# A change to a kernel

A Trainium2 kernel in raw Bass. Each change is traced through the code before it is run; then its result is given, and at the end why.

## The inputs

From the reference program:

~~~python
D_MODEL = 1024
BATCH = 1
SEQ = 1024
DEPTH = 1
CHUNK = 64
HEAD_DIM = 64
N_BRANCH = 4
BRANCH_WIDTH = D_MODEL // N_BRANCH
CONV_WIDTH = 3
SC_WIDTH = BRANCH_WIDTH
SB_HEADS = BRANCH_WIDTH // HEAD_DIM
SB_WIDTH = SB_HEADS * HEAD_DIM
SB_BLOCK = 128
RW_HEADS = BRANCH_WIDTH // HEAD_DIM
RW_WIDTH = RW_HEADS * HEAD_DIM
RW_DECAY_LORA = 64
RW_A_LORA = 64
RW_GATE_LORA = 128
RW_GN_EPS = 64e-5
RW_DECAY_SCALE = math.exp(-0.5)
SG_GROUPS = 4
SG_WIDTH = BRANCH_WIDTH
SG_GROUP_WIDTH = SG_WIDTH // SG_GROUPS
SG_CHUNK = 128
D_FF = ((8 * D_MODEL // 3 + 127) // 128) * 128
RMS_EPS = 1e-6
LN_EPS = 1e-5
SC_OFF = 0
SB_OFF = SC_OFF + 3 * SC_WIDTH
RW_OFF = SB_OFF + 3 * SB_WIDTH
RW_COLS = 3 * RW_WIDTH + RW_DECAY_LORA + RW_A_LORA + RW_GATE_LORA
SG_OFF = RW_OFF + RW_COLS
GATE_OFF = SG_OFF + 2 * SG_WIDTH
IN_COLS = GATE_OFF + N_BRANCH * D_MODEL
D_MIX = D_MODEL
A_HEAD_DIM = 64
A_HEADS = (D_MIX // 2) // A_HEAD_DIM
A_WIDTH = A_HEADS * A_HEAD_DIM
BLOCK = 128
B_HEADS = 8
def setup_inputs(seed=0):
    out = dict(first_inputs(seed))
    for name, value in second_inputs(seed + 1).items():
        if name != "x":
            out[name + "_2"] = value
    return out
def setup_inputs(seed=0):
    import zlib
    import numpy as np
    out = dict(_drawn_inputs(seed))
    spreads = {}
    factors = {'gate_b': 3.707,
     'rw_w2': 4.082,
     'rw_a0': 7.69,
     'rw_k_k': 8.0,
     'rw_k_a': 6.841,
     'rw_gn_g': 7.526,
     'rw_gn_b': 8.0,
     'sg_ln_g': 8.0,
     'sg_ln_b': 8.0,
     'sg_b': 6.434,
     'ffn_norm_g': 2.807,
     'rel_bias_2': 8.0,
     'norm_gain_2': 6.438,
     'a_q_gain_2': 8.0,
     'a_k_gain_2': 8.0,
     'q_c_gain_2': 8.0,
     'kv_c_gain_2': 8.0,
     'qn_gain_2': 8.0,
     'qr_gain_2': 8.0,
     'kn_gain_2': 8.0,
     'kr_gain_2': 8.0}
    for name, (base, spread) in spreads.items():
        noise = np.random.default_rng([zlib.crc32(name.encode()), seed]).standard_normal(out[name].shape)
        drawn = base * np.exp(spread * noise) if base else spread * noise
        out[name] = jnp.asarray(drawn.astype(out[name].dtype))
    for name, factor in factors.items():
        out[name] = (out[name] * factor).astype(out[name].dtype)
    return out
~~~

## The kernel

This version passes the check below. Parts that the changes do not touch are left out, as marked.

~~~python
import math
from contextlib import ExitStack
import numpy as np
import concourse.bass as bass
from concourse import mybir
P = 128
T = 1024
D = 1024
KT = D // P
HALF = 512
NB = T // P
BW = 256
# ... lines 13 to 49 left out
T_BR = 56
# ... lines 51 to 60 left out
P_BR = 56
P_WO = P_BR + 32
# ... lines 63 to 76 left out
def outs_through(t):
    if t < T_BR:
        return t + 1
    if t < T_WO:
        return P_BR + MERGE_ORDER.index((t - T_BR, 3)) + 1
# ... lines 82 to 95 left out
    return P_OUT + (t - T_OUT + 1)
def ffn_block(t):
    n = t - T_FFN
    if n < 4:
        f, u = 0, (0, 3, 4, 5)[n]
    else:
        f, u = 1 + (n - 4) // 6, (n - 4) % 6
        if f == FT // 2:
            u += 1
    if u in (1, 2):
        return "down", 2 * (f - 1), u - 1
    j = 2 * f + (u > 3)
    return "up", P * j + (P * FT if u in (3, 5) else 0)
def block_dmas(t):
    if T_BR <= t < T_WO or t == T_IN2 + IN2_ORDER.index(19) or t == T_UQ:
        return 4
    return 2 if t in (T_UKV, T_UQ + 1) else 1
def loaded_value(t):
    return 16 * sum(block_dmas(s) for s in range(t % 2, t + 1, 2))
def block_columns(t):
    return 768 if T_UQ <= t < T_OUT else 1024
def frees_before(p):
    if p < P_RW:
        return min(p, P_GATE) // 2
    return P_GATE // 2 + (p - P_RW) // 2
EARLY = 1
# ... lines 122 to 128 stand in the diff
    "w_split", "prm_clear", "prm_in", "rel_in", "par_in", "h_ready", "x_out", "gate_ready",
    "y_split", "p_ready", "bias_rows", "bias_out", "at_s", "q_split", "kv_split", "pos_in",
    "at_pt_copied0", "at_pt_copied1", "out_taken", "consts", "wsg_copied", "wsg_ready", "masks", "rk_m", "rk_p", "rk_lv",
    "merge_add", "quads", "causal", "square", "square_used", "col_t", "cols", "x_t",
    "v_turned", "v_taken", "sg_normed", "sg_mixed", "sg_done", "sb_z", "sb_pt_copied",
    "sb_cut", "sb_pt", "sb_y_free", "sb_y", "sb_run",
    "rk_z", "rk_th", "rk_lora", "rk_sig", "rk_kk1", "rk_square", "rk_ss", "rk_max", "rk_rinv", "rk_cum",
    "rk_exp", "rk_bonus", "rk_bonus_p", "rk_vb", "rk_prep", "rk_xg", "rk_mats", "rk_mats_taken",
    "rk_m_p", "rk_x", "rk_x_added", "rk_tok_t", "rk_tok0", "rk_tok1", "rk_diag", "rk_post", "rk_post0",
    "rk_post1", "rk_chain", "rk_local", "rk_state", "rk_y", "rk_y_sb", "rk_yc", "rk_yc_sb", "rk_yc_sq", "rk_var",
    "rk_var_ln", "rk_rstd", "rk_g", "rk_y_done",
    "g_split", "h_split", "bias_p", "n2_sq", "n2_ss", "n2_q", "at_z", "at_o_taken", "at_o",
    "at_p", "at_pt", "at_root", "at_half_gated", "rot", "sines",
    "hn_sq", "hn_ss", "rot_used", "rope_mid", "hn_rt", "mix_high", "c_high", "tiles",
    "out_t", "w_high", "root", "high", "x_turned", "tok_root", "x_scaled", "sc_done", "sg_var", "sg_root",
    "sb_e", "sb_p", "c_first", "silu", "g_raw", "g_high", "angles", "x_normed", "p_free0", "p_free1",
    "x_acc", "scaled", "m_split", "conv_mid", "n2_rt", "mix_split", "w_loaded0", "w_loaded1", "x_in0", "x_in1",
    "gate_stored0", "gate_stored1", "gate_in0", "gate_in1", "gate_in2", "gate_in3", "x_back0",
    "x_back1", "table_in0", "table_in1", "table_in2", "stored0", "stored1", "pool_own", "act_own", "dve_own",
)
def hybrid_layers(nc, x, mix_norm_g, w_in, gate_b, sc_conv_w, sc_out, sb_out, rw_mu, rw_w0, rw_w2,
                  rw_a0, rw_a2, rw_g2, rw_k_k, rw_k_a, rw_r_k, rw_gn_g, rw_gn_b, rw_out, sg_ln_g,
                  sg_ln_b, sg_w, sg_b, sg_out, w_o, ffn_norm_g, w_up, ffn_conv_w, w_down,
                  final_norm_g, positions_2, rel_bias_2, norm_gain_2, w_in_2, a_q_gain_2,
                  a_k_gain_2, q_c_gain_2, w_uq_2, kv_c_gain_2, w_ukv_2, qn_gain_2, qr_gain_2,
                  kn_gain_2, kr_gain_2, w_out_2, bucket_table, rope_freq, out):
# ... lines 155 to 157 left out
    with ExitStack() as ctx:
        base = [-(-nc.sbuf_base // 32) * 32]
        def at(name, shape, dtype, offset):
            return nc.alloc_sbuf_tensor_at(name, shape, dtype, offset=offset)
# ... lines 162 to 191 left out
        X0 = base[0]
        x_t = at("x_t", [P, KT, T], F32, X0)
        W0 = X0 + 32768
# ... lines 195 to 197 left out
        H0 = W0 + 24576
        h_hi = at("h_hi", [P, KT, T], FR, H0)
        h_lo = at("h_lo", [P, KT, T], FR, H0 + 32768)
        A0 = H0 + 65536
        K = 1024
# ... lines 203 to 217 left out
        zr = at("zr", [P, 8, T], F32, X0)
# ... lines 219 to 226 left out
        sb_sig = at("sb_sig", [P, 2, 2, T], F32, X0)
        sb_keep = at("sb_keep", [P, 2, T], F32, X0 + 16 * K)
        sb_run = at("sb_run", [P, 2, T], F32, X0 + 24 * K)
# ... lines 230 to 238 left out
        tok = [NB, P]
        blocks = [2, NB, C]
        a_tok = [at(f"a_tok{ft}", [P] + tok, F32, H0 + o * K) for ft, o in enumerate((0, 52))]
        b_tok = [at(f"b_tok{ft}", [P] + tok, F32, H0 + o * K) for ft, o in enumerate((4, 56))]
        k_tok = [at(f"k_tok{ft}", [P] + tok, F32, H0 + o * K) for ft, o in enumerate((8, 60))]
        v_tok = [at(f"v_tok{ft}", [P] + tok, F32, o) for ft, o in enumerate((H0 + 12 * K, A0 + 28 * K))]
        m_t = at("m_t", [P] + blocks, F32, H0 + 16 * K)
        inv = at("inv", [P] + blocks, F32, H0 + 20 * K)
        m_lv = [at(f"m_lv{z}", [P] + blocks, F32, H0 + (24 + 4 * z) * K) for z in range(2)]
        m_p = at("m_p", [P] + blocks, F32, H0 + 32 * K)
        inv_t = [at(f"inv_t{ft}", [P] + blocks, F32, o) for ft, o in enumerate((H0 + 36 * K, A0 + 16 * K))]
        n_t = [at(f"n_t{ft}", [P] + blocks, F32, o) for ft, o in enumerate((H0 + 40 * K, A0 + 20 * K))]
        rk_t = [at(f"rk_t{ft}", [P] + blocks, F32, o) for ft, o in enumerate((H0 + 44 * K, X0 + 16 * K))]
        rb_t = [at(f"rb_t{ft}", [P] + blocks, F32, o) for ft, o in enumerate((H0 + 48 * K, A0 + 32 * K))]
        nv = [at(f"nv{ft}", [P] + blocks, F32, A0 + o * K) for ft, o in enumerate((36, 52))]
        xa = [at(f"xa{ft}", [P] + blocks, F32, A0 + o * K) for ft, o in enumerate((48, 64))]
        xnv = [at(f"xnv{ft}", [P] + blocks, F32, X0 + o * K) for ft, o in enumerate((8, 12))]
        s_step = [at(f"s_step{ft}", [P, 2, NB, C], F32, A0 + o * K) for ft, o in enumerate((56, 60))]
        s_all = at("s_all", [P, NCH, 2, C], F32, H0 + 24 * K)
        y_sb = [zr[:, ft, :] for ft in range(2)]
        yc = [zr[:, 2 + ft, :] for ft in range(2)]
        yc_sq = [zr[:, 4 + ft, :] for ft in range(2)]
        y_rstd = [at(f"y_rstd{ft}", [P, T], F32, H0 + (28, 44)[ft] * K) for ft in range(2)]
        y_hi = [at(f"y_hi{j}", [P, T], FR, H0 + o * K) for j, o in enumerate((0, 36, 16, 20, 4, 8, 28, 44))]
        y_lo = [at(f"y_lo{j}", [P, T], FR, o * K + (A0 if j < 4 else H0))
                for j, o in enumerate((0, 4, 8, 12, 12, 24, 48, 56))]
# ... lines 265 to 270 stand in the diff
        m_lo = at("m_lo", [P, KT, T], FR, A0 + 32 * K)
        x_back = at("x_back", [P, 2, T], F32, H0 + 56 * K)
        x_mid = at("x_mid", [P, KT, T], F32, A0)
        hid = at("hid", [P, 4, T], F32, A0 + 32 * K)
        g_hi = at("g_hi", [P, 2, T], FR, X0)
        g_lo = at("g_lo", [P, 2, T], FR, X0 + 8 * K)
        q_2 = at("q_2", [P, 4, T], F32, X0)
        k_2 = at("k_2", [P, 4, T], F32, X0 + 16 * K)
        v_2 = at("v_2", [P, NB, 512], F32, A0)
        z_a = at("z_a", [P, 4, T], F32, A0 + 16 * K)
        vt_2 = at("vt_2", [P, 4, T], F32, A0 + 32 * K)
        z_b = at("z_b", [P, 4, T], F32, A0 + 32 * K)
        c_q = at("c_q", [P, 2, T], F32, A0 + 48 * K)
        c_kv = at("c_kv", [P, T], F32, A0 + 56 * K)
        k_rope = at("k_rope", [P, T], F32, A0 + 60 * K)
        nsq = at("nsq", [P, T], F32, A0 + 64 * K)
        nrt = at("nrt", [P, T], F32, A0 + 44 * K)
        sum_0 = ones_row
        sum_1 = at("sum_1", [P, T], F32, A0 + 44 * K)
        in_scale = ones_row
        fin_gain = small[:, 72:80]
        fin_weight = small[:, 88:96]
        mid_sq = at("mid_sq", [P, T], F32, A0 + 64 * K)
        end_sq = at("end_sq", [P, 4, T], F32, X0 + 16 * K)
        pos_i = at("pos_i", [P, T], I32, A0 + 32 * K)
        ang = at("ang", [P, T], F32, A0 + 36 * K)
        turns = at("turns", [P, T], F32, A0 + 40 * K)
        table_0 = w_raw
        table = at("table", [P, 2, 2, T], F32, H0 + 48 * K)
        buckets = at("buckets", [33, 1152], F32, A0 + 56 * K)
        bias_vec = at("bias_vec", [HEADS_A, 1152], F32, A0 + 48 * K)
        att_s = at("att_s", [P, 4, 2, T], F32, H0)
        att_pt = at("att_pt", [P, 2, 2 * NB, P], F32, H0 + 32 * K)
        cq_hi = at("cq_hi", [P, 2, T], FR, H0 + 20 * K)
        cq_lo = at("cq_lo", [P, 2, T], FR, H0 + 28 * K)
        ckv_hi = at("ckv_hi", [P, 1, T], FR, A0 + 64 * K)
        ckv_lo = at("ckv_lo", [P, 1, T], FR, A0 + 56 * K)
        hsq = at("hsq", [P, 2, T], F32, H0)
        hrt = at("hrt", [P, 2, T], F32, H0 + 8 * K)
        rope_tmp = at("rope_tmp", [P, T], F32, H0 + 16 * K)
        k_tmp = at("k_tmp", [P, T], F32, A0 + 64 * K)
        q_rope = at("q_rope", [P, 2, T], F32, H0 + 36 * K)
        k_tile = at("k_tile", [P, 4, 2, T], F32, X0)
        q_tile = [at(f"q_tile{j}", [P, 2, T], F32, o + 8 * K * (j % 2))
                  for j, o in enumerate((H0 + 48 * K, H0 + 48 * K, A0 + 48 * K, A0 + 48 * K))]
        v_b = at("v_b", [P, NB, 512], F32, A0)
        causal = ones_row
        mix_hi = at("mix_hi", [P, KT, T], FR, X0)
        mix_lo = at("mix_lo", [P, KT, T], FR, A0 + 16 * K)
        x_back2 = at("x_back2", [P, 2, T], F32, H0)
        x_out = at("x_out", [P, 2, T], F32, H0 + 8 * K)
        out_tok = at("out_tok", [P, 2, NB, P], F32, H0 + 16 * K)
# ... lines 323 to 334 left out
        def weight_dmas(t):
# ... lines 336 to 338 left out
            if t < T_BR:
                n = IN_ORDER[t] if t < T_GATE else 24 + t - T_GATE if t < T_RW else 12 + RW_ORDER[t - T_RW]
                return [(raw_block(z, 8), tile(w_in[0], P * n))]
            if t < T_WO:
                return [(w_raw[:, z, 256 * n:256 * n + 256].rearrange("p (k c) -> p k c", k=2),
                         tile(w[0], P * (t - T_BR)))
# ... lines 345 to 368 left out
                if t == T_UQ:
                    return ([(place(k, 0, 256, 32), heads(k, 0, 8, C, DQK)) for k in range(2)]
                            + [(place(k, 256, 384, C), heads(k, 0, 2, 0, C)) for k in range(2)])
                return [(place(k, 0, 384, C), heads(k, 2, 6, 0, C)) for k in range(2)]
            return [(raw_block(z, 8), tile(w_out_2[0], P * (t - T_OUT)))]
        class Waits:
            def __init__(self, eng, own):
                self.eng, self.own, self.seen = eng, own, {}
            def __call__(self, name, n=1):
                self.seen[name] = self.seen.get(name, 0) + n
                self.eng.wait_ge(s[name], self.seen[name])
            def after(self, ins):
                ins.then_inc(s[self.own], 1)
                self(self.own)
        def x_square(e, k):
            if e == 0:
                return (cos_t if k % 2 else mid_sq)[:, :]
            return end_sq[:, k % 4, :]
        def x_total(e):
            return (sum_0, sum_1, sum_2)[e][:, :]
        def x_scale(e):
            return (up_scale, in_scale, fin_scale)[e][:, :]
        def slot(p):
            if P_FFN <= p < P_IN2 and p % 4 >= 2:
                return sm[:, 2 * (p % 2):2 * (p % 2) + 2, :].rearrange("p a b -> p (a b)")
            if P_BR <= p < P_BR + EARLY:
# ... lines 395 to 400 stand in the diff
            return sm[:, ch % 2, :].rearrange("p (f u c) -> p f u c", f=2, u=4)[:, :, u, :]
        def slot_frees(p):
            return frees_before(p - 2 if P_FFN + 2 <= p < P_IN2 else p)
        def bank(b):
            if b < 4:
                return sm[:, b, :]
            return gp[:, (b - 4) // 2, HALF * (b % 2):HALF * (b % 2) + HALF]
        PAIRS = 2 * NB
        def sb_chunks(m):
            before = sum(n // 4 + 1 for n in range(m))
            return [(c, before + c) for c in range(m // 4 + 1)]
        def sb_blocks(m, c):
            return [2 * k + hh for k in range(2 * c, min(2 * c + 2, m // 2 + 1)) for hh in range(2)]
        def sb_pieces(step):
            starts = [(m, step - SB_START[m]) for m in range(PAIRS)]
            turns = [(m, step - SB_START[m + 1]) for m in range(PAIRS)]
            return ([(m, c - 1) for m, c in turns if 1 <= c <= m // 4 + 1],
                    [(m, c) for m, c in turns if 0 <= c <= m // 4],
                    [(m, c) for m, c in starts if 0 <= c <= m // 8])
        def sb_scores_through(m, c):
            return sum(2 * (n // 8 + 1) for n in range(m)) + 2 * (c + 1)
        def at_unit(u):
            return u // 8 % 4, BLOCK_ORDER[u % 8]
        def at_chunks(u):
            before = sum(BLOCK_ORDER[n] // 2 + 1 for n in range(u % 8))
            first = PAIR_CHUNKS * (u // 8) + before
# ... lines 427 to 438 left out
        def at_small(kind, u, hh=None):
            c = 96 + 8 * kind + 2 * (u % 4)
            return small[:, c:c + 2] if hh is None else small[:, c + hh:c + hh + 1]
        @block.sync
        def _(sp):
# ... lines 444 to 475 left out
            sp.dma_start(buckets[:, :], bucket_table).then_inc(s["rel_in"], 16)
            sp.dma_start(freq[:, :], rope_freq).then_inc(s["par_in"], 16)
            taps = ffn_conv_w[0].rearrange("w (t p) -> (w t) p", p=P)
            sp.dma_start(prm[:, 1, :], taps[0:P]).then_inc(s["prm_in"], 16)
            sp.dma_start(prm[0:4, 2, :], taps[P:P + 4]).then_inc(s["prm_in"], 16)
            for n, a in enumerate((sg_ln_g[0], sg_ln_b[0])):
                sp.dma_start(row_g[:, n, :], a.partition_broadcast(P)).then_inc(s["par_in"], 16)
            sp.dma_start(lora[0:64, 0, :], rw_w2[0]).then_inc(s["par_in"], 16)
            sp.dma_start(lora[64:128, 0, :], rw_a2[0]).then_inc(s["par_in"], 16)
            sp.dma_start(lora[:, 1, :], rw_g2[0]).then_inc(s["par_in"], 16)
            sp.dma_start(sg_bias[:, :], sg_b[0]).then_inc(s["par_in"], 16)
            sp.dma_start(sg_w_raw[:, :, :], sg_w[0].rearrange("g t s -> t g s")).then_inc(s["par_in"], 16)
            load_weights(1)
            wait("x_turned", 2 * NB)
            sp.dma_start(x_spill, x_t[:, :, :]).then_inc(s["x_out"], 16)
            for t in range(2, T_GATE + 2):
                load_weights(t)
                if t == 4:
                    wait("bias_rows")
                    sp.dma_start(bias_spill, bias_vec[:, :]).then_inc(s["bias_out"], 16)
            for g in range(32):
                load_weights(T_GATE + 2 + g)
                sp.wait_ge(s["gate_ready"], g + 1)
                sp.dma_start(gates_spill[g], gate_out[:, g % 2, :]).then_inc(s[f"gate_stored{g % 2}"], 16)
            for t in range(T_RW + 2, T_BR + 2):
# ... lines 501 to 509 stand in the diff
            sp.wait_ge(s["rk_post"], 3)
            load_gate(0, 0)
            load_gate(0, 1)
# ... lines 513 to 529 stand in the diff
                if d >= 2:
                    p = P_WO + d - 2
                    sp.wait_ge(s[f"p_free{p % 2}"], frees_before(p) + 1)
                sp.dma_start(x_back[:, d % 2, :], x_spill[:, d, :]).then_inc(s[f"x_back{d % 2}"], 16)
                load_weights(T_WO + 2 + d)
            load_weights(T_FFN + 2)
            load_weights(T_FFN + 3)
            with sp.Fori(0, FT // 2 - 1) as i:
                for u in range(6):
                    sp.wait_ge(s["w_split"], 6 * i + (T_FFN + 3 + u))
                    kind, a, *half = ffn_block(T_FFN + 4 + u)
                    if kind == "up":
                        dst, src = raw_block(u % 2, 8), w_up[0][:, bass.ds(2 * P * i + a, P)]
                    else:
                        c = HALF * half[0]
                        dst, src = raw_block(u % 2, 2), w_down[0][bass.ds(2 * P * i + P * a, 2 * P), c:c + HALF]
                    sp.dma_start(dst, src.rearrange("(k p) c -> p k c", p=P)).then_inc(s[f"w_loaded{u % 2}"], 16)
            for t in range(T_IN2 - 2, T_IN2 + 2):
                load_weights(t)
            for t in range(T_IN2 + 2, T_UKV):
                load_weights(t)
                if t == T_IN2 + 12:
                    sp.wait_ge(s["x_normed"], KT)
                    sp.dma_start(x_spill, x_mid[:, :, :]).then_inc(s["x_out"], 16)
                if t == T_IN2 + 3:
                    sp.dma_start(pos_i[:, :], positions_2[0].partition_broadcast(P)).then_inc(s["pos_in"], 16)
# ... lines 556 to 573 left out
            for d in range(KT):
# ... lines 575 to 578 left out
                if d >= 2:
                    p = P_OUT + d - 2
                    sp.wait_ge(s[f"p_free{p % 2}"], frees_before(p) + 1)
# ... lines 582 to 594 left out
        def _(pool):
# ... lines 596 to 612 left out
            def split_weights(t):
# ... lines 614 to 617 left out
                if T_BR < t <= T_WO:
# ... lines 619 to 626 left out
            def fold_mask(n):
                wait.after(pool.tensor_tensor(masks[:, n, :], mask_full[:, 0:C], mask_full[:, C:P], ALU.add))
# ... lines 629 to 650 left out
            pool.tensor_tensor(center, center, ident[:, :], ALU.add).then_inc(s["masks"], 1)
# ... lines 652 to 671 left out
            for t in range(T_RW + 1, T_BR + 1):
                split_weights(t)
            def split_branch(n, y):
                for ft in range(2):
# ... lines 676 to 679 left out
                    pool.tensor_tensor(y_lo[j][:, :], y[:, ft, :], y_hi[j][:, :].bitcast(F32), ALU.subtract) \
                        .then_inc(s["y_split"], 1)
# ... lines 682 to 685 left out
                    if z == 10:
                        pool.wait_ge(s["sc_done"], 1)
                        pool.wait_ge(s["rk_post"], 3)
                        split_branch(0, y_a)
                    if n == 2:
                        pool.wait_ge(s["rk_p"], 2 * (z - 1) - 1)
                    elif n > 2:
                        pool.wait_ge(s["rk_p"], 2 * (z - 2))
                    pool.tensor_tensor(m_lv[n % 2][:, :, :, :].rearrange("p h u c -> p (h u) c"),
                                       m_t[:, :, :, :].rearrange("p h u c -> p (h u) c"),
                                       masks[:, 3 + n, :].unsqueeze(1).to_broadcast([P, NCH, C]),
                                       ALU.mult).then_inc(s["rk_lv"], 1)
            rk_levels(0)
            pool.wait_ge(s["rk_tok_t"], 7)
            for ft in range(2):
                ends = small[:, 32 + 16 * ft:48 + 16 * ft].rearrange("p (u q) -> p q u", q=2)
                for q in range(2):
                    ins = pool.tensor_tensor(s_step[ft][:, q], masks[:, 0, :].unsqueeze(1).to_broadcast([P, NB, C]),
                                             ends[:, q].unsqueeze(2).to_broadcast([P, NB, C]), ALU.mult)
                ins.then_inc(s["rk_diag"], 1)
            rk_levels(1)
            pool.wait_ge(s["rk_lv"], 10)
            pool.wait_ge(s["sg_done"], 4)
            split_branch(1, y_d)
            split_weights(T_BR + 1)
            for q, (d, n) in enumerate(MERGE_ORDER):
# ... lines 712 to 730 stand in the diff
            quads = quad_ones[:, :].rearrange("p (b c) -> p b c", b=4)
            select(quads, [[-32, 4], [0, 32]], 0, 1)
            select(quads, [[32, 4], [0, 32]], 31, -1)
            wait.after(pool.memset(rope_turn[:, :], 0.0))
            turn = rope_turn[:, :].rearrange("p (b h c) -> p b h c", b=4, h=2)
            select(turn[:, :, 1, :], [[-32, 4], [-1, 16]], 0, 1, ALU.not_equal, 1.0)
            select(turn[:, :, 0, :], [[-32, 4], [-1, 16]], -16, 1, ALU.not_equal, -1.0)
            pool.drain().then_inc(s["quads"], 1)
            def accumulate(e, k):
                pool.wait_ge(s["square"], KT * e + k + 1)
                if k == 1:
                    pool.wait_ge(s["square_used"], e)
                else:
                    pool.wait_ge(s["x_acc"], 6 * e + k - 1)
                pool.tensor_tensor(x_total(e), x_square(e, 0) if k == 1 else x_total(e), x_square(e, k), ALU.add) \
                    .then_inc(s["x_acc"], 1)
            for d in range(KT):
                split_weights(T_WO + 2 + d)
                if 1 <= d < KT - 1:
                    accumulate(0, d)
            for t in range(T_FFN + 2, T_IN2 + 1):
                split_weights(t)
            for k in range(1, 4):
                accumulate(1, k)
            split_weights(T_IN2 + 1)
            pool.wait_ge(s["h_split"], 4 * KT)
# ... lines 757 to 803 left out
        def _(pe):
# ... lines 805 to 962 left out
            for z in range(2):
                pe.wait_ge(s[f"p_free{z}"], frees_before(P_GATE))
# ... lines 965 to 1030 left out
            def rk_mats_m(ft):
                pe.wait_ge(s["rk_prep"], ft + 1)
                rk_products(ft, 2, rk_b[ft], rk_a[ft])
                if ft == 0:
                    pe.wait_ge(s["p_free1"], frees_before(P_BR))
# ... lines 1036 to 1038 left out
            def rk_mats_rest(ft):
# ... lines 1040 to 1043 left out
                if ft == 0:
                    pe.wait_ge(s["p_free0"], frees_before(P_BR))
# ... lines 1046 to 1124 left out
            def merge(d, n, halves=(0, 1)):
                t, q = T_BR + d, MERGE_ORDER.index((d, n))
                p = P_BR + q
                if halves[0] == 0:
                    pe.wait_ge(s["w_split"], t + 1)
                    pe.wait_ge(s[f"p_free{p % 2}"], frees_before(p))
                    if 0 < q < EARLY:
                        pe.wait_ge(s[f"p_free{(p - 1) % 2}"], frees_before(p - 1) + 1)
                for half in halves:
                    c = slice(HALF * half, HALF * half + HALF)
                    o = slot(p)[:, c]
                    for k in range(2):
                        if d == 0 and half == 0:
                            wait("y_split")
# ... lines 1139 to 1211 left out
            for ft in range(2):
                pe.wait_ge(s["rk_y_sb"], ft + 1)
                if ft == 1:
                    p = P_BR + EARLY - 1
                    pe.wait_ge(s[f"p_free{p % 2}"], frees_before(p) + 1)
                head_sum(y_sb[ft], 2 * ft, "rk_yc", center)
            for ft in range(2):
# ... lines 1219 to 1221 left out
                head_sum(yc_sq[ft], 2 * ft, "rk_var")
# ... lines 1223 to 1227 left out
            for d, n in MERGE_ORDER[EARLY + 2:]:
# ... lines 1229 to 1280 left out
            for n in range(24):
                if n == 0:
                    follow(T_IN2, P_IN2, h_hi, h_lo, "h_split", 1)
                    for z in range(2):
                        pe.wait_ge(s[f"p_free{z}"], frees_before(P_IN2 + z))
# ... lines 1286 to 1300 left out
                elif 12 <= i < 16:
                    p = P_IN2 + i
                    pe.wait_ge(s[f"p_free{p % 2}"], frees_before(p) + 1)
# ... lines 1304 to 1317 left out
            for z in range(2):
                pe.wait_ge(s[f"p_free{z}"], frees_before(P_LATENT))
# ... lines 1320 to 1374 left out
            def latent(n):
# ... lines 1376 to 1382 left out
                pe.wait_ge(s[f"p_free{p % 2}"], frees_before(p))
# ... lines 1384 to 1417 left out
            for z in range(2):
                pe.wait_ge(s[f"p_free{z}"], frees_before(P_OUT))
# ... lines 1420 to 1429 left out
            def turn_out(d):
                p = P_OUT + d
                pe.wait_ge(s[f"p_free{p % 2}"], frees_before(p) + 1)
# ... lines 1433 to 1438 left out
            for d in range(KT):
                t, p = T_OUT + d, P_OUT + d
                pe.wait_ge(s["w_split"], t + 1)
                pe.wait_ge(s[f"p_free{p % 2}"], frees_before(p))
# ... lines 1443 to 1448 left out
        def _(act):
# ... lines 1450 to 1563 left out
            act.wait_ge(s["p_free0"], frees_before(P_RW) + 1)
# ... lines 1565 to 1583 left out
            act.wait_ge(s["p_free1"], frees_before(P_BR))
# ... lines 1585 to 1601 left out
                    post_0(1, nv[0], 1)
                elif z == 6:
                    post_0(3, xnv[0], 1)
                elif z == 8:
                    post_0(6, nv[1], 1)
            post_0(8, xnv[1], 0)
            def high_weights(t):
                act.wait_ge(s[f"w_loaded{t % 2}"], loaded_value(t))
                act.wait_ge(s["p_ready"], outs_through(t - 2))
                act.copy(w_hi[:, t % 2, :], w_raw[:, t % 2, :]).then_inc(s["w_high"], 1)
            high_weights(T_BR + 1)
            act.wait_ge(s["rk_y"], 1)
            for ft in range(2):
                act.copy(y_sb[ft].rearrange("p (u q c) -> p q u c", q=2, c=C),
                         gp[:, ft, :].rearrange("p (q u c) -> p q u c", q=2, c=C)).then_inc(s["rk_y_sb"], 1)
            for ft in range(2):
                act.wait_ge(s["rk_yc"], ft + 1)
                act.activation(yc_sq[ft], sm[:, 2 * ft:2 * ft + 2, :].rearrange("p a b -> p (a b)"), ACT.Square) \
                    .then_inc(s["rk_yc_sq"], 1)
            for ft in range(2):
                act.wait_ge(s["rk_var"], ft + 1)
                act.activation(y_rstd[ft][:, :], sm[:, 2 * ft:2 * ft + 2, :].rearrange("p a b -> p (a b)"),
                               ACT.Ln, bias=GN_EPS, scale=1.0 / C).then_inc(s["rk_var_ln"], 1)
                act.wait_ge(s["rk_var_ln"], ft + 1)
                act.activation(y_rstd[ft][:, :], y_rstd[ft][:, :], ACT.Exp, scale=-0.5).then_inc(s["rk_rstd"], 1)
            for ft in range(2):
# ... lines 1628 to 1635 stand in the diff
            act.wait_ge(s["cols"], 3)
            wait.after(act.activation(fin_weight, fin_weight, ACT.Ln))
            wait.after(act.activation(fin_weight, fin_weight, ACT.Exp, scale=0.5))
            for d in range(KT):
                p = P_WO + d
                act.wait_ge(s[f"p_free{p % 2}"], frees_before(p) + 1)
                x_high(d, pcol("ffn_g", d))
                x_squared(0, d)
            x_rooted(0)
            def taps(tap, j, i):
                return col[:, bass.ds(2 * i + (ROWS["conv"] + 2 * FT * tap + 2 + j), 1)]
            def first_tap(i, buf, j, p):
                act.wait_ge(s["scaled"], 4 * i + (5 + buf))
                act.activation(hid[:, buf, :], slot(p), ACT.Copy, scale=taps(2, j, i)) \
                    .then_inc(s["c_first"], 1)
            def gate_silu(i, buf, p):
                act.wait_ge(s[f"p_free{p % 2}"], 6 * i + (frees_before(p) + 1))
                act.activation(hid[:, buf, :], hid[:, buf, :], ACT.Silu).then_inc(s["silu"], 1)
            def g_high(i, k):
                act.wait_ge(s["g_raw"], 2 * i + (3 + k))
                act.copy(g_hi[:, k, :], hid[:, 2 * k + 1, :]).then_inc(s["g_high"], 1)
            for n in range(4):
                if n in (1, 3):
                    gate_silu(-1, n - 1, P_FFN + 12 + n - 1)
                first_tap(-1, n, (0, FT, 1, FT + 1)[n], P_FFN + 12 + n)
                if n in (1, 3):
# ... lines 1662 to 1680 left out
            for d in range(KT):
                p = P_IN2 - KT + d
                act.wait_ge(s[f"p_free{p % 2}"], frees_before(p) + 1)
# ... lines 1684 to 1693 left out
            for n in range(24):
# ... lines 1695 to 1712 left out
                if n < 12:
                    act.wait_ge(s[f"p_free{p % 2}"], frees_before(p) + 1)
# ... lines 1715 to 1752 left out
            at = {n: i for i, (n, _, _) in enumerate(NORMED)}
            for n in range(len(LATENT) + 1):
# ... lines 1755 to 1763 left out
                if n in at:
                    i = at[n]
                    act.wait_ge(s[f"p_free{p % 2}"], frees_before(p) + 1)
# ... lines 1767 to 1779 left out
        def _(dve):
# ... lines 1781 to 1812 left out
            wait.after(dve.tensor_scalar(k_a_rest[:, :], col[:, ROWS["k_a"]:ROWS["k_a"] + 2], -1.0, 1.0,
                                         ALU.mult, ALU.add))
            wait.after(dve.tensor_scalar(a_q_scaled[:, :], pcol("a_q"), -0.125, None, ALU.mult))
            wait.after(dve.tensor_scalar(small[:, 64:72], col[:, ROWS["mu"]:ROWS["mu"] + 8], -1.0, 1.0,
                                         ALU.mult, ALU.add))
# ... lines 1818 to 1820 left out
            dve.tensor_scalar(fin_weight, fin_weight, RMS_EPS, None, ALU.add).then_inc(s["cols"], 1)
# ... lines 1822 to 1846 left out
            dve.tensor_tensor(v_sg[:, :, :], v_sg[:, :, :],
                              row_g[:, 1, :].unsqueeze(1).to_broadcast([P, NB, BW]), ALU.add) \
# ... lines 1849 to 1854 left out
            def gate_mixed(b):
# ... lines 1856 to 1859 left out
                wait.after(dve.tensor_tensor(mixed, mixed, sg_bias_t[:, ft, :].unsqueeze(1).to_broadcast([P, 4, P]),
                                             ALU.add))
# ... lines 1862 to 1864 left out
            for n in range(2):
                t = IN_ORDER.index(4 + n)
# ... lines 1867 to 1871 left out
                dve.wait_ge(s[f"p_free{t % 2}"], frees_before(t) + 1)
                wait.after(dve.tensor_scalar(acc, cx, pcol("sc_w", 4 + n), None, ALU.mult))
                for shift in (1, 2):
                    wait.after(dve.scalar_tensor_tensor(
                        acc[:, shift:T], cx[:, 0:T - shift], pcol("sc_w", 4 - 2 * shift + n),
                        acc[:, shift:T], ALU.mult, ALU.add))
# ... lines 1878 to 1891 left out
            def rk_shift(i):
                j, done = RW_ORDER[i], f"p_free{i % 2}"
                dve.wait_ge(s["rk_z"], i + 1)
                dve.scalar_tensor_tensor(zr[:, j, 1:T], gp[:, i % 2, 0:T - 1], pcol("mu", j), zr[:, j, 1:T],
                                         ALU.mult, ALU.add).then_inc(s[done], 1)
                dve.wait_ge(s[done], frees_before(P_RW + i) + 1)
# ... lines 1898 to 1907 left out
            def prep_decay(ft):
                dve.wait_ge(s["rk_sig"], 2 * ft + 1)
                wait.after(dve.tensor_tensor_scan(rk_l[:, :], ones_row[:, :], rk_f[ft][:, :], 0.0, ALU.mult, ALU.add))
                dve.tensor_tensor(rk_lx[:, :], rk_l[:, :], rk_f[ft][:, :], ALU.subtract).then_inc(s["rk_cum"], 1)
                dve.wait_ge(s["rk_sig"], 2 * ft + 2)
                wait.after(dve.tensor_scalar(rk_b[ft][:, :], rk_a[ft][:, :], pcol("k_a", ft), k_a_rest[:, ft:ft + 1],
                                             ALU.mult, ALU.add))
# ... lines 1915 to 1934 left out
            def prep_ends(ft):
# ... lines 1936 to 1939 left out
                dve.tensor_scalar(rk_vb[ft], rk_vb[ft], pcol("gn_b", ft), None, ALU.add)
# ... lines 1941 to 1965 left out
            def rk_mats_m(ft):
# ... lines 1967 to 1972 left out
                for x in (inv, inv_t[ft]):
                    dve.tensor_tensor(flat(x), flat(x), mask(0), ALU.add).then_inc(s["rk_mats_taken"], 1)
# ... lines 1975 to 1981 left out
            def rk_rounds(ft, beside):
                dve.wait_ge(s["rk_mats_taken"], 5 * ft + 2)
                for n in range(1, 6):
# ... lines 1985 to 1987 left out
                    for hh in range(2):
# ... lines 1989 to 1991 left out
                        if n < 5:
                            dve.tensor_tensor(inv[:, hh], inv[:, hh], eight(2 + hh), ALU.add)
                        dve.tensor_tensor(inv_t[ft][:, hh], inv_t[ft][:, hh], eight(4 + hh), ALU.add) \
# ... lines 1995 to 2006 left out
            def post_step(ft, n):
                dve.wait_ge(s["rk_diag"], ft + 1)
                dve.wait_ge(s["rk_post"], n)
                dve.tensor_tensor(flat(s_step[ft]), flat(s_step[ft]), chunks(gp[:, 1, :]), ALU.add) \
                    .then_inc(s["rk_post1"], 1)
            def post_q(ft, n, z):
                dve.wait_ge(s["rk_post"], n)
                zq = zr[:, ft, :].rearrange("p (u q c) -> p q u c", q=2, c=C)
                dve.tensor_tensor(zq, zq, gp[:, z, :].rearrange("p (q u c) -> p q u c", q=2, c=C), ALU.add) \
                    .then_inc(s["rk_post1"], 1)
            def post_1(n):
                if n == 0:
                    post_xa(0, 2)
                elif n == 1:
                    post_step(0, 4)
                elif n == 2:
                    post_q(0, 5, 1)
            dve.wait_ge(s["masks"], 1)
            rk_mats_m(0)
            rk_mats_rest(0)
            rk_rounds(0, tokens_1)
            rk_mats_rest(1)
            rk_rounds(1, post_1)
            post_xa(1, 7)
            post_step(1, 9)
            post_q(1, 10, 0)
            def merge_low(d):
                wait("high")
                dve.tensor_tensor(m_lo[:, d, :], merged[:, d % 2, :], m_hi[:, d, :].bitcast(F32),
                                  ALU.subtract).then_inc(s["m_split"], 1)
            def gate_product(q):
                d, n = MERGE_ORDER[q]
                if d >= 2 and n == 0:
                    wait("m_split")
                p = P_BR + q
# ... lines 2042 to 2050 stand in the diff
                    merge_low(d - 1)
            gate_product(0)
            for ch in range(NCH - 1):
                dve.wait_ge(s["rk_chain"], ch + 1)
                dve.tensor_copy(s_all[:, ch + 1, :, :], state_place(ch)).then_inc(s["rk_state"], 1)
            def y_low(ft):
                wait("high")
                dve.tensor_tensor(y_lo[6 + ft][:, :], y_c[:, ft, :], y_hi[6 + ft][:, :].bitcast(F32),
                                  ALU.subtract).then_inc(s["y_split"], 1)
            for ft in range(2):
                dve.wait_ge(s["rk_yc_sq"], ft + 1)
                dve.tensor_copy(yc[ft], sm[:, 2 * ft:2 * ft + 2, :].rearrange("p a b -> p (a b)")) \
                    .then_inc(s["rk_yc_sb"], 1)
            dve.wait_ge(s["rk_yc_sb"], 2)
            def normed(ft):
                dve.wait_ge(s["rk_rstd"], ft + 1)
                wait.after(dve.tensor_tensor(yc[ft], yc[ft], y_rstd[ft][:, :], ALU.mult))
                wait.after(dve.scalar_tensor_tensor(yc[ft], yc[ft], pcol("gn_g", ft), rk_vb[ft], ALU.mult, ALU.add))
                dve.wait_ge(s["rk_g"], ft + 1)
                dve.tensor_tensor(y_c[:, ft, :], yc[ft], sm[:, 2 * ft:2 * ft + 2, :].rearrange("p a b -> p (a b)"),
                                  ALU.mult).then_inc(s["rk_y_done"], 1)
            gate_product(1)
# ... lines 2073 to 2083 stand in the diff
                p = P_WO + d
                dve.wait_ge(s["p_ready"], p + 1)
                dve.wait_ge(s[f"x_back{d % 2}"], 16 * (d // 2 + 3))
                dve.tensor_tensor(x_mid[:, d, :], gp[:, p % 2, :], x_back[:, d % 2, :], ALU.add) \
                    .then_inc(s[f"p_free{p % 2}"], 1)
                x_low(d, pcol("ffn_g", d))
            def taps(tap, j, i):
                return col[:, bass.ds(2 * i + (ROWS["conv"] + 2 * FT * tap + 2 + j), 1)]
            def conv(i, buf, j, p):
                ps = slot(p)
                dve.wait_ge(s["p_ready"], 12 * i + (p + 1))
                dve.tensor_tensor(ps, ps, up_scale[:, :], ALU.mult).then_inc(s["scaled"], 1)
                dve.wait_ge(s["c_first"], 4 * i + (5 + buf))
                dve.scalar_tensor_tensor(hid[:, buf, 1:T], ps[:, 0:T - 1], taps(1, j, i), hid[:, buf, 1:T],
                                         ALU.mult, ALU.add).then_inc(s["conv_mid"], 1)
                dve.wait_ge(s["conv_mid"], 4 * i + (5 + buf))
                dve.scalar_tensor_tensor(hid[:, buf, 2:T], ps[:, 0:T - 2], taps(0, j, i), hid[:, buf, 2:T],
                                         ALU.mult, ALU.add).then_inc(s[f"p_free{p % 2}"], 1)
            def glu(i, k, p):
                dve.wait_ge(s[f"p_free{p % 2}"], 6 * i + (frees_before(p) + 1))
                dve.wait_ge(s["silu"], 2 * i + (3 + k))
                g = hid[:, 2 * k + 1, :]
                dve.tensor_tensor(g, hid[:, 2 * k, :], g, ALU.mult).then_inc(s["g_raw"], 1)
                dve.wait_ge(s["g_high"], 2 * i + (3 + k))
                dve.tensor_tensor(g_lo[:, k, :], g, g_hi[:, k, :].bitcast(F32), ALU.subtract) \
                    .then_inc(s["g_split"], 1)
            def add_down(i, u, p, last=False):
                for j in range(4):
# ... lines 2112 to 2115 left out
                    for z in range(2):
                        dve.wait_ge(s[f"p_free{z}"], 6 * i + (frees_before(p) - 2))
                    dve.tensor_tensor(x_mid[:, d, :], x_mid[:, d, :], slot(p + j), ALU.add) \
# ... lines 2119 to 2152 left out
            def add_rope(view, place, tmp):
# ... lines 2154 to 2157 left out
                dve.tensor_tensor(view, view, tmp, ALU.add).then_inc(s["rot_used"], 1)
            dve.wait_ge(s["root"], 2)
            for n in range(24):
# ... lines 2161 to 2174 left out
                elif n == 3:
                    wait.after(dve.tensor_scalar(turns[:, :], ang[:, :], 1.0 / (2 * math.pi), ROUND, ALU.mult, ALU.add))
                    wait.after(dve.tensor_scalar(turns[:, :], turns[:, :], -ROUND, None, ALU.add))
                elif n == 4:
                    for part in TURN:
                        wait.after(dve.scalar_tensor_tensor(ang[:, :], turns[:, :], -part, ang[:, :],
                                                            ALU.mult, ALU.add))
# ... lines 2182 to 2186 left out
                elif n == 10:
                    dve.wait_ge(s["x_normed"], KT)
                    wait.after(dve.tensor_scalar(sin_t[:, :], ang[:, :], -PI_IN, PI_IN, ALU.max, ALU.min))
                    wait.after(dve.tensor_scalar(ang[:, :], ang[:, :], math.pi / 2, None, ALU.add))
                elif n == 11:
                    wait.after(dve.tensor_scalar(turns[:, :], ang[:, :], math.pi, -2 * math.pi, ALU.is_gt, ALU.mult))
                    wait.after(dve.tensor_tensor(ang[:, :], ang[:, :], turns[:, :], ALU.add))
# ... lines 2194 to 2205 left out
            def attention(units, table_of, s_buf, pt_buf, gate, step):
                def scores(u, hh):
# ... lines 2208 to 2210 left out
                    dve.tensor_tensor_reduce(
                        out=s_buf[:, u % 4, hh, 0:w],
                        in0=sm[:, 2 * hh:2 * hh + 2, :].rearrange("p a b -> p (a b)")[:, 0:w],
                        in1=tab[:, T - w:T], scale=1.0, scalar=3e38, op0=ALU.add, op1=ALU.min,
# ... lines 2215 to 2272 left out
            def q_roped(j, pieces):
                for r in pieces:
                    dve.wait_ge(s["n2_q"], 11 + 6 + 2 * j + r // 2 + 1)
                    rows = slice(32 * r, 32 * r + 32)
                    ins = dve.tensor_tensor(q_tile[2 * j + r // 2][(C, 32)[r % 2]:(C, 32)[r % 2] + 32, r % 2, :],
                                            q_rope[rows, j, :], rope_tmp[rows, :], ALU.add)
                return ins
            at = {n: i for i, (n, _, _) in enumerate(NORMED)}
# ... lines 2281 to 2307 left out
            for z in range(2):
                dve.wait_ge(s[f"p_free{z}"], frees_before(P_OUT))
            wait("causal")
            attention(range(UNITS, 2 * UNITS), lambda u, hh: causal, att_s, att_pt, z_b, 1)
            for d in range(KT):
# ... lines 2313 to 2317 left out
                dve.tensor_tensor(x_out[:, d % 2, :], gp[:, p % 2, :], x_back2[:, d % 2, :], ALU.add) \
# ... lines 2319 to 2325 left out
def shape_tables():
# ... lines 2327 to 2331 left out
    count = sum(((dist >= 0) & (dist % d == 0) & (dist <= w)).astype(int)
# ... lines 2333 to 2338 left out
def kernel(**inputs):
# ... lines 2340 to 2344 left out
    for name in _INS + ["bucket_table", "rope_freq"]:
        a = {"bucket_table": table, "rope_freq": freq}.get(name)
        a = np.ascontiguousarray(inputs[name] if a is None else a)
# ... lines 2348 to 2353 left out
~~~

## The check

Each version is built for the chip and then run in the instruction-level simulator with its race detector on. The run must end, and the outputs must be finite and agree with the reference within bounds. A version can fail by a data race, a semaphore race, a deadlock, NaN or inf, wrong values, a read of memory that it has not written, or a refusal by the build. The simulator fills memory that was never written with NaN and refuses most reads of bytes that still belong to an earlier tile.

## Change 1, to the kernel above

~~~diff
--- before.py
+++ after.py
@@ -122,7 +122,7 @@
 MERGE_ORDER = [(0, 0), (0, 1), (1, 0), (1, 1), (0, 2), (1, 2), (0, 3), (1, 3)] + \
     [(d, n) for d in range(2, KT) for n in range(4)]
 def merge_adds(q):
-    return sum(n > 0 for _, n in MERGE_ORDER[:q + 1])
+    return sum(n > 1 for _, n in MERGE_ORDER[:q + 1])
 PRM_DMAS = 15 + 6 + 2
 PAR_DMAS = 2 + 6
 SEMS = (
@@ -265,6 +265,7 @@
         gate_in = [at(f"gate_in{n}", [P, T], F32, o) for n, o in enumerate((
             A0 + 24 * K, H0 + 40 * K, A0 + 64 * K, A0 + 28 * K))]
         gate_first = at("gate_first", [P, T], F32, A0 + 36 * K)
+        gate_second = [at(f"gate_second{n}", [P, T], F32, o) for n, o in ((2, H0 + 60 * K), (3, X0 + 20 * K))]
         merged = at("merged", [P, 2, T], F32, A0 + 16 * K)
         gated = [at(f"gated{z}", [P, T], F32, H0 + o * K) for z, o in enumerate((52, 32))]
         m_hi = at("m_hi", [P, KT, T], FR, X0)
@@ -395,6 +396,8 @@
                 return sm[:, 2:4, :].rearrange("p a b -> p (a b)")
             return gp[:, p % 2, :]
         def gate_place(d, n):
+            if n >= 2 and d == 1:
+                return gate_second[n - 2]
             return gate_first if n == 0 and d < 2 else gate_in[n]
         def state_place(ch):
             u = ch // 2 % 4
@@ -501,9 +504,9 @@
                 load_weights(t)
             for z in range(2):
                 sp.wait_ge(s[f"gate_stored{z}"], 16 * 16)
-            def load_gate(d, n):
-                if d:
-                    p = P_BR + MERGE_ORDER.index((d - 1, n))
+            def load_gate(d, n, user=None):
+                if user is not None:
+                    p = P_BR + MERGE_ORDER.index((user, n))
                     sp.wait_ge(s[f"p_free{p % 2}"], frees_before(p) + 1)
                 sp.dma_start(gate_place(d, n)[:, :], gates_spill[8 * BRANCH_GATES[n] + d]) \
                     .then_inc(s[f"gate_in{n}"], 16)
@@ -513,17 +516,18 @@
             load_weights(T_BR + 2)
             sp.wait_ge(s["rk_post"], 10)
             load_gate(0, 2)
-            load_gate(1, 0)
-            load_gate(1, 1)
+            load_gate(1, 0, 0)
             sp.wait_ge(s["rk_y"], 1)
             load_gate(0, 3)
+            load_gate(1, 2)
+            load_gate(1, 1, 0)
+            sp.wait_ge(s["rk_var"], 2)
+            load_gate(1, 3)
             load_weights(T_BR + 3)
-            load_gate(1, 2)
-            load_gate(1, 3)
             sp.wait_ge(s["rk_y_done"], 2)
             for d in range(2, KT):
                 for n in range(4):
-                    load_gate(d, n)
+                    load_gate(d, n, 0 if d == 2 and n >= 2 else d - 1)
                 load_weights(T_BR + 2 + d)
             sp.wait_ge(s["p_ready"], P_WO)
             for d in range(KT):
@@ -712,19 +716,17 @@
                 if q == EARLY:
                     pool.wait_ge(s["rk_y"], 1)
                     split_branch(2, y_b)
-                if n == 0:
-                    if d >= 2:
+                if n < 2:
+                    if d >= 2 and n == 0:
                         split_weights(T_BR + d + 1)
                     continue
                 p = P_BR + q
                 pool.wait_ge(s[f"p_free{p % 2}"], frees_before(p) + 1)
-                if n == 1:
-                    pool.wait_ge(s[f"p_free{(p - 1) % 2}"], frees_before(p - 1) + 1)
-                else:
-                    pool.wait_ge(s["merge_add"], merge_adds(q - 1))
+                if merge_adds(q) > 1:
+                    pool.wait_ge(s["merge_add"], merge_adds(q) - 1)
                 pool.tensor_tensor(merged[:, d % 2, :], merged[:, d % 2, :], gated[q % 2][:, :], ALU.add) \
                     .then_inc(s["merge_add"], 1)
-                if (d, n) == (0, 3):
+                if (d, n) == (1, 2):
                     split_weights(T_BR + 2)
             split_weights(T_WO + 1)
             wait.after(pool.memset(quad_ones[:, :], 1.0))
@@ -1628,8 +1630,8 @@
                 act.wait_ge(s["rk_y_done"], ft + 1)
                 act.copy(y_hi[6 + ft][:, :], y_c[:, ft, :]).then_inc(s["high"], 1)
             for d in range(KT):
-                if d:
-                    high_weights(T_BR + d + 1)
+                if d < KT - 1:
+                    high_weights(T_BR + d + 2)
                 act.wait_ge(s["merge_add"], merge_adds(MERGE_ORDER.index((d, 3))))
                 act.copy(m_hi[:, d, :], merged[:, d % 2, :]).then_inc(s["high"], 1)
             logs_and_exps()
@@ -2042,9 +2044,13 @@
                 dve.wait_ge(s["p_ready"], p + 1)
                 dve.wait_ge(s[f"gate_in{n}"], 16 * (d + 1))
                 o = merged[:, d % 2, :] if n == 0 else gated[q % 2][:, :]
-                if n and q >= 3:
+                if n and q >= 2 and merge_adds(q - 2):
                     dve.wait_ge(s["merge_add"], merge_adds(q - 2))
                 dve.tensor_tensor(o, slot(p), gate_place(d, n)[:, :], ALU.mult).then_inc(s[f"p_free{p % 2}"], 1)
+                if n == 1:
+                    for z in (p - 1, p):
+                        dve.wait_ge(s[f"p_free{z % 2}"], frees_before(z) + 1)
+                    wait.after(dve.tensor_tensor(merged[:, d % 2, :], merged[:, d % 2, :], gated[q % 2][:, :], ALU.add))
                 if d == 1 and n == 3:
                     merge_low(0)
                 if d >= 2 and n == 1:
@@ -2073,11 +2079,10 @@
             gate_product(2)
             for ft in range(2):
                 normed(ft)
-            gate_product(3)
             for ft in range(2):
                 y_low(ft)
-                gate_product(4 + ft)
-            for q in range(6, 4 * KT):
+                gate_product(3 + ft)
+            for q in range(5, 4 * KT):
                 gate_product(q)
             merge_low(KT - 1)
             for d in range(KT):
~~~

### Trace

1. Hunks in order.
- `merge_adds` now counts n > 1 only.
- New `gate_second[0]` at H0+60K and `gate_second[1]` at X0+20K, 4 KiB per partition each.
- `gate_place` returns them for (1,2) and (1,3).
- `load_gate` takes `user`, whose `p_free` it waits on.
- SP reorders gate loads: (1,2) follows `rk_y`, (1,3) follows `rk_var` 2, and d=2, n≥2 waits on user 0.
- Pool drops the n=1 add, waits `merge_adds(q) - 1`, and `split_weights(T_BR + 2)` moves to (1,2).
- ACT calls `high_weights(T_BR + d + 2)` for d < 7.
- DVE takes over the n=1 add, with a changed `merge_add` wait.
- DVE moves `gate_product(3)` after `y_low(0)`.

2. Counts. The order q=0..7 is (0,0),(0,1),(1,0),(1,1),(0,2),(1,2),(0,3),(1,3). `merge_adds` is 0 for q≤3, then 1,2,3,4 for q=4..7, 4 at q=8,9, 5 at q=10, 6 at q=11, 16 at q=31. Pool increments once per n≥2, total 16. ACT waits 3 for d=0, 4 for d=1, 6 for d=2, 16 for d=7, each the count of the (d,3) add. P_BR=56 is even, so p%2 = q%2 and `frees_before(p) + 1` is the count made by product q. The counts agree.

3. Does `gate_second[1]` overwrite live bytes? X0+20K..24K is `zr[:, 5, :]` = `yc_sq[1]`, the upper half of `sb_keep`, and `m_hi[:, 5, :]`. `rk_t[1]` ends at X0+20K. ACT writes `yc_sq[1]` and increments `rk_yc_sq`; PE reads it in `head_sum(yc_sq[ft], 2 * ft, "rk_var")`. The load follows `sp.wait_ge(s["rk_var"], 2)`. The body of `head_sum` is left out; ACT's `act.wait_ge(s["rk_var"], ft + 1)` shows one count per ft, so 2 marks the ft=1 matmuls. DVE reads the buffer at q=7 after `gate_in3` ≥ 32. ACT writes `m_hi[:, 5]` after `merge_add` ≥ 12, and Pool's add at q=7 waited on product 7's `p_free`. The printed lines order all three uses.

4. `gate_second[0]` at H0+60K..64K overlaps `k_tok[1]` and `x_back[:, 1]`; `y_lo[7]` at H0+56K ends at 60K. The load follows `rk_post` ≥ 10 and `rk_y` ≥ 1. The PE readers of `k_tok[1]` are left out, so their place relative to `rk_y` is not printed. `x_back` loads follow `sp.wait_ge(s["p_ready"], P_WO)` and the `p_free` waits of later gate loads, long after product 5. DVE reads it after `gate_in2` ≥ 32. No printed access conflicts.

5. Reuse of `gate_in`. `load_gate(1, 0, 0)` waits on product 0, the reader of `gate_first`. `load_gate(1, 1, 0)` waits on product 1. At d=2, n=2 and 3 wait on products 4 and 6, the last readers of `gate_in[2]` and `gate_in[3]`. At d=2, n=0 writes `gate_in[0]` after product 2. From d=3 the user is d-1. Every buffer reuse has its wait.

6. Can different DMAs meet a `gate_in` wait? Before the change every load with d>0 waited for product (d-1,n), which had itself passed `gate_in{n}` ≥ 16·d, so one DMA per semaphore was in flight. Now:
`load_gate(0, 2)` follows `rk_post` 10 and increments `gate_in2` by 16.
`load_gate(1, 2)` has `user=None` and increments the same `gate_in2`.
The waits between them are `p_free0` for product 0 and `rk_y` ≥ 1. Product 0 waited only on `gate_in0` and `p_ready`. `rk_y` comes from PE's chain, and the only printed wait on `gate_in2` is DVE's, first reached at `gate_product(4)`, after `normed` and so after `rk_y`. Nothing orders the completion of (0,2) before the issue of (1,2). The Trainium skill, DMA: Bandwidth & Descriptors, states that with two DMAs in flight on one semaphore, early engine completions of the second can fill the count, and that completion is not FIFO per issuing engine. DVE's `dve.wait_ge(s[f"gate_in{n}"], 16 * (d + 1))` at q=4 asks for 16.

7. The same test on `gate_in3`. `load_gate(0, 3)` follows `rk_y`. Before `load_gate(1, 3)` stand the wait on product 1 and `rk_var` ≥ 2. Neither depends on `gate_in3`, whose first wait is at q=6. Product 6 waits for 16. At d=2 the load waits on product 4 or 6, which saw only 16, while product 5 or 7 waits for 32: (1,3) and (2,3) are unordered against the wait for 32.

8. Is there a deadlock in the weights? ACT at d=0 calls `high_weights(58)`: it needs `load_weights(T_BR + 2)`, issued early, and `p_ready` ≥ `outs_through(56)` = 56+6+1 = 63, PE's merge (0,3). That merge needs `y_split` of `y_low` and slot 0 freed by product 4, with `w_split` 57. DVE runs `y_low(0)`, product 3, `y_low(1)`, product 4, and the `high` counts come from ACT's `y_hi` copies ahead of the loop. Product 3 needs gate (1,1), which needs only product 1 and `rk_y`. Pool calls `split_weights(58)` after the q=5 add; PE's (0,3) needs no Pool step later than that. Product 6 needs `merge_add` 1, already given. Pool then adds q=6 and ACT's wait for 3 clears. `load_weights(T_BR + 3)` blocks SP until that split; (1,3) is now issued ahead of it. At d=1, `high_weights(59)` needs `p_ready` 64, merge (1,3), which needs product 5. `merge_low(0)` takes the `high` of d=0. At d=6, `high_weights(64)` needs merge (6,3), whose weights 62 were split at (5,0). Its load is issued after the d=6 gate loads, which wait on d=5 products. PE lines 1139 to 1228 are partly left out; the printed waits form no cycle.

9. The new DVE add: two SBUF inputs starting at partition 0, legal. It waits on products p-1 and p. At q=3, p-1 is (1,0), the writer of `merged[:, 1]`. At q=9, (2,0) writes `merged[:, 0]`. `wait.after` completes it before DVE's next instruction.
Pool's add at q=4 waits on product 4, issued after the q=1 add completed. At q=5 the same holds for the q=3 add.
Reuse of `gated`: q=3 overwrites `gated[1]`, last read by DVE's own completed add. q=5 waits `merge_adds(3)` = 0, skipped, and the reader was the q=3 add. q=6 waits 1, q=7 waits 2, q=9 waits 4, q=10 waits 4, q=11 waits 4 with the reader being the q=9 add, q=14 waits 6. Product 8 overwrites `merged[:, 0]` after `wait("m_split")`. These accesses are ordered.

10. Weighing. The buffer placements close on printed waits, apart from the unprinted readers of `k_tok[1]`, which leave a data race possible but unshown. What follows from printed lines is the removed wait before `load_gate(1, 2)` and `load_gate(1, 3)`: two unordered DMAs on `gate_in2` and on `gate_in3`. It exists on every schedule as a matter of ordering and is likely first met at `gate_in2`, with the wait for 16 at q=4. The forecast is a semaphore race.

Verdict before the run: it fails with a semaphore race (chance of passing: 27 in 100).

### Result

The version failed with a semaphore race.

~~~text
SemaphoreRace: DVE (I-15378) increments semaphore 108:y_split from 6 to 7 and is not ordered after PE (I-7806)'s wait for it >= 5, which can be met by Pool (I-1306) (incremented it to 5) and also by this update: on hardware the wait may pass after either.
~~~

## Trying a fix

PE's `wait("y_split")` reaches 5 in merge (0,2). Pool's `split_branch(2, y_b)` gives 5 and 6; DVE's `y_low(0)` raises 6 to 7. Formerly `gate_product(3)` preceded `y_low` and waited for `merge_add` 1, Pool's q=1 add, placed after that split. The change moves that add to DVE and skips the wait for `merge_adds` 0; DVE first waits on `merge_add` at q=6. Nothing printed then orders 7 after 5 or after PE's wait. A DVE wait for 6 before `y_low` covers PE's waits for 5 and 6 and keeps the new product order. The same slip, named by step 7, affects `gate_in3` at 32: each later load must wait for the earlier load's full count, so `load_gate` is the place.

~~~diff
--- before.py
+++ after.py
@@ -506,4 +506,6 @@
                 sp.wait_ge(s[f"gate_stored{z}"], 16 * 16)
             def load_gate(d, n, user=None):
+                if d:
+                    sp.wait_ge(s[f"gate_in{n}"], 16 * d)
                 if user is not None:
                     p = P_BR + MERGE_ORDER.index((user, n))
@@ -2080,4 +2082,5 @@
             for ft in range(2):
                 normed(ft)
+            dve.wait_ge(s["y_split"], 6)
             for ft in range(2):
                 y_low(ft)
~~~

DVE's increments to 7 and 8 now follow Pool's to 5 and 6, and every gate load follows the earlier loads on its semaphore. Pool's third split needs `rk_y` but no later DVE product, and each SP wait asks only for loads already issued, so no cycle appears. Counts and space are unchanged. The main risk is a hidden data race at X0+20K or H0+60K, whose users are partly left out, or another order lost with the n=1 add. Chance of passing: 76 in 100.

The patched version passed the check.

The pass confirms both waits together; neither was run alone, and the patched version was not run on a chip. The `y_split` wait cures the reported race. "each later load must wait" overstates: only (1,2), (1,3) and (2,3) lacked that order; for the other loads except (2,2) the product that they wait on had passed the same gate count. Given up is the overlap of those three loads with the earlier load on their semaphore.

## Why change 1 failed

An increment that a wait for at least a count did not count, and that could meet it in place of one counted, must be ordered after that wait or after the increments counted. `merge_add` ≥ 1 supplied this, because Pool's (0,1) add came after its last branch split. Without it, DVE could count for a lagging Pool, and PE could read `y_lo` bytes that Pool has not yet written. A chip is exposed too: Trainium Architecture — The Big Picture, in the Trainium skill, states that engines synchronize only through semaphores.

The trace in hindsight. The verdict was right by a cause that the message does not bear out: steps 6, 7 and 10 blamed `gate_in2` and `gate_in3`. Step 10 is false where it says that the fault is first met at `gate_in2`: the run stopped on `y_split`, at `y_low(0)`, which stands before `gate_product(4)`. Step 8 tested `y_split` for deadlock alone. Its sentence that `load_weights(T_BR + 3)` blocks SP until the split of 58 does not hold by the rule of the printed feed-forward loads, where the load of tile t waits for `w_split` ≥ t - 1: that asks here for the split of 57, which Pool makes before its merge loop. The body of `load_weights` is left out. Step 9 judged q=3's dropped `merge_add` wait for `gated[1]` alone and missed that it also ordered `y_low`. The counts recompute correctly. As to the claims of steps 6 and 7 on the gate loads, the failing run named only `y_split`, and the patched version orders those loads. Steps 3, 4 and 8 rested on left-out PE lines; the patched version shows no race or deadlock there.

To carry over. When work moves between engines or a wait becomes conditional on a recounted value, list every semaphore that two engines, or two DMAs in flight, increment and, where a wait could be met by the second's increments in place of the first's, find the wait that keeps the second's increments behind the first's or behind the wait that counts the first's. A removed wait may have supplied that order for a semaphore other than its own.
